# Routing-mix phase of the PEER block: low-half production split between accumulating DMA and VectorE, whole-step one-hot matmuls, and a later activation-table preload

A Trainium2 kernel in raw Bass, reviewed for correctness before it was run.

## The reference

~~~python
import math
import jax
import jax.numpy as jnp
from jax import lax
import numpy as np
D_MODEL = 1024
BATCH = 1
SEQ = 256
DEPTH = 2
CHUNK = 64
HEAD_DIM = 64
BLOCK_Q = 128
EPS = 1e-6
A_HEADS = 8
A_KV_HEADS = 2
WINDOW = 128
WINDOW_CHUNKS = WINDOW // CHUNK
B_HEADS = 8
C_HEADS = 8
N_BRANCHES = 3
A_Q = A_HEADS * HEAD_DIM
A_KV = A_KV_HEADS * HEAD_DIM
B_W = B_HEADS * HEAD_DIM
C_W = C_HEADS * HEAD_DIM
IN_SIZES = (A_Q, A_KV, A_KV, B_W, B_W, B_W, B_HEADS, C_W, C_W, C_W, N_BRANCHES * D_MODEL)
IN_COLS = sum(IN_SIZES)
FORGET_OFF = A_Q + 2 * A_KV + 3 * B_W
PEER_HEADS = 8
PEER_NKEYS = 128
PEER_EXPERTS = PEER_NKEYS * PEER_NKEYS
PEER_DKEY = 128
PEER_TOPK = 16
PEER_BLOCK = 128
ADA_PARTS = 6
kernel_name = "chunk_causal_hybrid_gated_mixers_peer"
def rms_norm(x, g):
    xf = x.astype(jnp.float32)
    y = xf * lax.rsqrt(jnp.mean(xf * xf, axis=-1, keepdims=True) + EPS)
    return (y * g.astype(jnp.float32)).astype(x.dtype)
def alibi_slopes(n_heads):
    return jnp.exp2(-8.0 * (jnp.arange(n_heads, dtype=jnp.float32) + 1.0) / n_heads)
def split_points():
    pts, acc = [], 0
    for s in IN_SIZES[:-1]:
        acc += s
        pts.append(acc)
    return pts
def window_sink_attention(q, k, v, sinks):
    bsz, seq, hq, d = q.shape
    hkv = k.shape[2]
    grp = hq // hkv
    nb = seq // BLOCK_Q
    qb = q.reshape(bsz, nb, BLOCK_Q, hkv, grp, d)
    kb = k.reshape(bsz, nb, BLOCK_Q, hkv, d)
    vb = v.reshape(bsz, nb, BLOCK_Q, hkv, d)
    def band(t):
        prev = jnp.concatenate([jnp.zeros_like(t[:, :1]), t[:, :-1]], axis=1)
        return jnp.concatenate([prev, t], axis=2)
    kband, vband = band(kb), band(vb)
    s = jnp.einsum('bnqhgd,bnkhd->bnhgqk', qb, kband,
                   preferred_element_type=jnp.float32) * (1.0 / math.sqrt(d))
    blk = jnp.arange(nb)[:, None, None]
    qpos = jnp.arange(BLOCK_Q)[None, :, None]
    kpos = jnp.arange(2 * BLOCK_Q)[None, None, :] - BLOCK_Q
    chunk_diff = qpos // CHUNK - ((kpos + BLOCK_Q) // CHUNK - BLOCK_Q // CHUNK)
    mask = (chunk_diff >= 0) & (chunk_diff < WINDOW_CHUNKS) & (blk * BLOCK_Q + kpos >= 0)
    dist = jnp.abs(qpos - kpos)[0].astype(jnp.float32)
    slopes = alibi_slopes(hq).reshape(hkv, grp)
    s = s - slopes[:, :, None, None] * dist
    s = jnp.where(mask[None, :, None, None], s, -jnp.inf)
    sink = sinks.astype(jnp.float32).reshape(hkv, grp)[:, :, None, None]
    m = jnp.maximum(jnp.max(s, axis=-1, keepdims=True), sink)
    p = jnp.exp(s - m)
    p = p / (jnp.sum(p, axis=-1, keepdims=True) + jnp.exp(sink - m))
    o = jnp.einsum('bnhgqk,bnkhd->bnqhgd', p.astype(v.dtype), vband)
    return o.reshape(bsz, seq, hq * d)
def forgetting_attention(q, k, v, log_f):
    bsz, seq, h, d = q.shape
    nb = seq // BLOCK_Q
    cum = jnp.cumsum(log_f, axis=1).transpose(0, 2, 1)
    kpos = jnp.arange(seq)
    scale = 1.0 / math.sqrt(d)
    def block(i):
        start = i * BLOCK_Q
        qi = lax.dynamic_slice_in_dim(q, start, BLOCK_Q, axis=1)
        ci = lax.dynamic_slice_in_dim(cum, start, BLOCK_Q, axis=2)
        s = jnp.einsum('bqhd,bkhd->bhqk', qi, k, preferred_element_type=jnp.float32) * scale
        s = s + ci[..., :, None] - cum[..., None, :]
        qpos = start + jnp.arange(BLOCK_Q)
        s = jnp.where(kpos[None, :] <= qpos[:, None], s, -jnp.inf)
        p = jax.nn.softmax(s, axis=-1)
        return jnp.einsum('bhqk,bkhd->bqhd', p.astype(v.dtype), v)
    o = lax.map(block, jnp.arange(nb))
    return o.transpose(1, 0, 2, 3, 4).reshape(bsz, seq, h * d)
def stick_breaking_attention(q, k, v):
    bsz, seq, h, d = q.shape
    nb = seq // BLOCK_Q
    kpos = jnp.arange(seq)
    scale = 1.0 / math.sqrt(d)
    def block(i):
        start = i * BLOCK_Q
        qi = lax.dynamic_slice_in_dim(q, start, BLOCK_Q, axis=1)
        z = jnp.einsum('bqhd,bkhd->bhqk', qi, k, preferred_element_type=jnp.float32) * scale
        qpos = start + jnp.arange(BLOCK_Q)
        causal = kpos[None, :] < qpos[:, None]
        log_beta = jax.nn.log_sigmoid(z)
        log_rest = jnp.where(causal, jax.nn.log_sigmoid(-z), 0.0)
        tail = lax.cumsum(log_rest, axis=3, reverse=True) - log_rest
        a = jnp.where(causal, jnp.exp(log_beta + tail), 0.0)
        return jnp.einsum('bhqk,bkhd->bqhd', a.astype(v.dtype), v)
    o = lax.map(block, jnp.arange(nb))
    return o.transpose(1, 0, 2, 3, 4).reshape(bsz, seq, h * d)
def parallel_mixers(h, w_in, b_gate, q_norm_a, k_norm_a, sinks, q_norm_b, k_norm_b,
                    b_forget, w_out_a, w_out_b, w_out_c, w_out):
    bsz, seq, _ = h.shape
    proj = h @ w_in
    qa, ka, va, qb, kb, vb, fb, qc, kc, vc, gl = jnp.split(proj, split_points(), axis=-1)
    def heads(t, n):
        return t.reshape(bsz, seq, n, HEAD_DIM)
    ya = window_sink_attention(rms_norm(heads(qa, A_HEADS), q_norm_a),
                               rms_norm(heads(ka, A_KV_HEADS), k_norm_a),
                               heads(va, A_KV_HEADS), sinks)
    log_f = jax.nn.log_sigmoid((fb + b_forget).astype(jnp.float32))
    yb = forgetting_attention(rms_norm(heads(qb, B_HEADS), q_norm_b),
                              rms_norm(heads(kb, B_HEADS), k_norm_b),
                              heads(vb, B_HEADS), log_f)
    yc = stick_breaking_attention(heads(qc, C_HEADS), heads(kc, C_HEADS), heads(vc, C_HEADS))
    gates = jax.nn.sigmoid(gl.reshape(bsz, seq, N_BRANCHES, D_MODEL) + b_gate)
    merged = (gates[:, :, 0] * (ya @ w_out_a)
              + gates[:, :, 1] * (yb @ w_out_b)
              + gates[:, :, 2] * (yc @ w_out_c))
    return merged @ w_out
def peer_ffn(h, w_query, q_norm_peer, sub_keys_1, sub_keys_2, expert_u, expert_v):
    bsz, seq, dm = h.shape
    half = PEER_DKEY // 2
    qr = rms_norm((h @ w_query).reshape(bsz, seq, PEER_HEADS, PEER_DKEY), q_norm_peer)
    s1 = jnp.einsum('bshd,hnd->bshn', qr[..., :half], sub_keys_1, preferred_element_type=jnp.float32)
    s2 = jnp.einsum('bshd,hnd->bshn', qr[..., half:], sub_keys_2, preferred_element_type=jnp.float32)
    v1, i1 = lax.top_k(s1, PEER_TOPK)
    v2, i2 = lax.top_k(s2, PEER_TOPK)
    n_cand = PEER_TOPK * PEER_TOPK
    cand_s = (v1[..., :, None] + v2[..., None, :]).reshape(bsz, seq, PEER_HEADS, n_cand)
    cand_i = (i1[..., :, None] * PEER_NKEYS + i2[..., None, :]).reshape(bsz, seq, PEER_HEADS, n_cand)
    top_s, top_pos = lax.top_k(cand_s, PEER_TOPK)
    idx = jnp.take_along_axis(cand_i, top_pos, axis=-1)
    g = jax.nn.softmax(top_s, axis=-1)
    nb = (bsz * seq) // PEER_BLOCK
    n_sel = PEER_HEADS * PEER_TOPK
    hb = h.reshape(nb, PEER_BLOCK, dm)
    ib = idx.reshape(nb, PEER_BLOCK, n_sel)
    gb = g.reshape(nb, PEER_BLOCK, n_sel)
    def block(args):
        hx, ix, gx = args
        u = jnp.take(expert_u, ix, axis=0)
        act = jax.nn.gelu(jnp.einsum('td,ted->te', hx, u, preferred_element_type=jnp.float32))
        vv = jnp.take(expert_v, ix, axis=0)
        return jnp.einsum('te,ted->td', (gx * act).astype(vv.dtype), vv)
    out = lax.map(block, (hb, ib, gb))
    return out.reshape(bsz, seq, dm).astype(h.dtype)
def setup_inputs(seed: int = 0) -> dict:
    key = jax.random.key(seed)
    ks = jax.random.split(key, 24)
    f32 = jnp.float32
    D, L = D_MODEL, DEPTH
    def nrm(k, shape, scale):
        return jax.random.normal(k, shape, f32) * scale
    col_scale = jnp.ones((IN_COLS,), f32).at[FORGET_OFF:FORGET_OFF + B_HEADS].set(0.1)
    return {
        'x': nrm(ks[0], (BATCH, SEQ, D), 1.0),
        'c': nrm(ks[1], (BATCH, D), 1.0),
        'w_ada': nrm(ks[2], (L, D, ADA_PARTS * D), 0.5 * D ** -0.5),
        'b_ada': nrm(ks[3], (L, ADA_PARTS * D), 0.02),
        'norm1_g': 1.0 + nrm(ks[4], (L, D), 0.02),
        'w_in': nrm(ks[5], (L, D, IN_COLS), D ** -0.5) * col_scale,
        'b_gate': nrm(ks[6], (L, N_BRANCHES, D), 0.02),
        'q_norm_a': 1.0 + nrm(ks[7], (L, HEAD_DIM), 0.02),
        'k_norm_a': 1.0 + nrm(ks[8], (L, HEAD_DIM), 0.02),
        'sinks': nrm(ks[9], (L, A_HEADS), 0.5),
        'q_norm_b': 1.0 + nrm(ks[10], (L, HEAD_DIM), 0.02),
        'k_norm_b': 1.0 + nrm(ks[11], (L, HEAD_DIM), 0.02),
        'b_forget': 2.0 + 4.0 * jax.random.uniform(ks[12], (L, B_HEADS), f32),
        'w_out_a': nrm(ks[13], (L, A_Q, D), A_Q ** -0.5),
        'w_out_b': nrm(ks[14], (L, B_W, D), B_W ** -0.5),
        'w_out_c': nrm(ks[15], (L, C_W, D), C_W ** -0.5),
        'w_out': nrm(ks[16], (L, D, D), D ** -0.5),
        'norm2_g': 1.0 + nrm(ks[17], (L, D), 0.02),
        'w_query': nrm(ks[18], (L, D, PEER_HEADS * PEER_DKEY), D ** -0.5),
        'q_norm_peer': 1.0 + nrm(ks[19], (L, PEER_DKEY), 0.02),
        'sub_keys_1': nrm(ks[20], (L, PEER_HEADS, PEER_NKEYS, PEER_DKEY // 2), (PEER_DKEY // 2) ** -0.5),
        'sub_keys_2': nrm(ks[21], (L, PEER_HEADS, PEER_NKEYS, PEER_DKEY // 2), (PEER_DKEY // 2) ** -0.5),
        'expert_u': nrm(ks[22], (L, PEER_EXPERTS, D), D ** -0.5),
        'expert_v': nrm(ks[23], (L, PEER_EXPERTS, D), 0.5),
    }
def reference(x, c, w_ada, b_ada, norm1_g, w_in, b_gate, q_norm_a, k_norm_a, sinks,
              q_norm_b, k_norm_b, b_forget, w_out_a, w_out_b, w_out_c, w_out, norm2_g,
              w_query, q_norm_peer, sub_keys_1, sub_keys_2, expert_u, expert_v):
    for l in range(DEPTH):
        mod = jax.nn.silu(c) @ w_ada[l] + b_ada[l]
        sh1, sc1, g1, sh2, sc2, g2 = jnp.split(mod[:, None, :], ADA_PARTS, axis=-1)
        h = rms_norm(x, norm1_g[l]) * (1.0 + sc1) + sh1
        x = x + g1 * parallel_mixers(h, w_in[l], b_gate[l], q_norm_a[l], k_norm_a[l], sinks[l],
                                     q_norm_b[l], k_norm_b[l], b_forget[l], w_out_a[l],
                                     w_out_b[l], w_out_c[l], w_out[l])
        h = rms_norm(x, norm2_g[l]) * (1.0 + sc2) + sh2
        x = x + g2 * peer_ffn(h, w_query[l], q_norm_peer[l], sub_keys_1[l], sub_keys_2[l],
                              expert_u[l], expert_v[l])
    return x
_drawn_inputs = setup_inputs
def setup_inputs(seed=0):
    import zlib
    import numpy as np
    out = dict(_drawn_inputs(seed))
    spreads = {}
    factors = {'norm1_g': 5.408,
     'b_gate': 8.0,
     'q_norm_a': 8.0,
     'k_norm_a': 8.0,
     'sinks': 7.264,
     'q_norm_b': 8.0,
     'k_norm_b': 8.0,
     'norm2_g': 3.197,
     'q_norm_peer': 3.22}
    for name, (base, spread) in spreads.items():
        noise = np.random.default_rng([zlib.crc32(name.encode()), seed]).standard_normal(out[name].shape)
        drawn = base * np.exp(spread * noise) if base else spread * noise
        out[name] = jnp.asarray(drawn.astype(out[name].dtype))
    for name, factor in factors.items():
        out[name] = (out[name] * factor).astype(out[name].dtype)
    return out
~~~

## The kernel before

This version passed the check below.

Parts that the change does not touch are left out, as marked.

~~~python
import concourse.bass as bass
from concourse import mybir
from contextlib import ExitStack
DEPTH, SEQ, D = 2, 256, 1024
P = 128
KC = D // P
COLS = SEQ + 2
U_AT = (78, 24)
HD = 64
HEADS = 8
EPS = 1e-6
PEER_HEADS, TOPK, NKEYS = 8, 16, 128
NEG = -1e30
N_QKV = 31
N_GATE = 3 * KC
DENSE = N_QKV + N_GATE
N_IN = DENSE + 1
N_BR = 12
N_OUT = KC
N_QUERY = KC
N_PEER = 2 * NKEYS
EARLY = 96
SCRATCH_AT = 88
EXP_AT = 80
WIDE = EARLY - 4
BLOCKS = WIDE // 4
ADDS = ((BLOCKS + 1) // 2, BLOCKS // 2)
ROUTE_AT = 84
STEPS = NKEYS - EARLY
QUADS = SEQ // 4
STEP_TOK = SEQ // STEPS
GATE_UNIT = 2.0 ** 14
T_BR = N_IN
T_OUT = T_BR + N_BR
T_QUERY = T_OUT + N_OUT
T_PEER = T_QUERY + N_QUERY
T_MIX = T_PEER + EARLY
T_DOWN = T_PEER + NKEYS
TILES = T_PEER + N_PEER
assert TILES == T_DOWN + NKEYS and STEP_TOK == 8
N_ADA = 6 * KC
ADA_FIRST = 2 * KC
ADA_QKV = 3 * KC
ADA_LATE = 3 * KC
ADA_SLOTS = 2
LATE_SLOTS = 4
LATE_AT = 32
MG1, MS2, MC2, MG2, MS1, MC1 = (KC * n for n in range(6))
H_2, H_READY = KC, 2 * KC
HI_MERGED, HI_2, HI_READY = KC, 2 * KC, 3 * KC
M_MIX, M_MERGED, M_2, M_READY = KC, KC + 6, 2 * KC + 6, 3 * KC + 6
RAW = 4
SPLIT = 4
AHEAD = 3
O_BR = DENSE
O_OUT = O_BR + N_BR
O_QUERY = O_OUT + N_OUT
O_PEER = O_QUERY + N_QUERY
OUTS = O_PEER + NKEYS
QA, KA, VA, FG, QB, KB, VB, QC, KCT, VC = 0, 4, 5, 6, 7, 11, 15, 19, 23, 27
NORM_A, SCORE_A, EXP_A, TURN_A, VALUE_A, Y_A = 6, 9, 11, 13, 14, 18
NORM_BQ, NORM_BK = 13, 17
FORGET_AT = 16
SCORE_B, EXP_B, TURN_B, VALUE_B, Y_B = 20, 22, 24, 25, 29
STICK = (28, 33, 38, 43)
SIGMOID = (47, 49)
ADA_AT = (7, 17, 18, 20, 21, 22, 24, 25, 26, 27, 31, 32, 33, 36, 37, 38, 41, 42, 43, 46, 47, 49, 50, 51)
MIX_AT = (KC, 0, 4)
H1_AT = ((0, 1, 2), (3,), (4,), (5,), (6,), (7,), (), ())
N_U = 7
FRONT = tuple((n, 0) for n in range(KC, 2 * KC)) + ((0, 1),) + tuple((n, 0) for n in range(1, KC))
N_TURNED = sum(turned for _, turned in FRONT)
H_AT = ((), (0, 1), (2,), (3,), (4,), (5,), (6, 7), ())
MERGED_AT = (0, 1, 2, 3, 8, 9, 10, 11)
PB_ADA, PG1, PG2, PBG = 0, 48, 56, 64
PQA, PKA, PQB, PKB, PSINK, PBF, PQP, PONE = 88, 89, 90, 91, 93, 101, 102, 103
NPAR = 104
C_ID, C_ONE, C_EPS, C_C, C_PICK = 0, 128, 256, 257, 257 + KC
NCONST = 257 + KC + HEADS
X_BLK, X_TRI, X_CM, X_BT = 0, 128, 256, 640
NMIX = 1024
def trunk(nc, stream, par_dram, const_dram, mix_dram, taba_dram, keys_dram, front_dram, ada_dram, x_dram, out_dram):
    f32, f32r, u32, f16 = mybir.dt.float32, mybir.dt.float32r, mybir.dt.uint32, mybir.dt.float16
    ALU, ACT, AX = mybir.AluOpType, mybir.ActivationFunctionType, mybir.AxisListType
    ctx = ExitStack()
    with ctx:
        def sb(name, shape, dt=f32):
            return ctx.enter_context(nc.sbuf_tensor(name, shape, dt))
        def sem(name):
            return ctx.enter_context(nc.semaphore(name))
# ... lines 91 to 94 left out
        with nc.sbuf_tensor("hot_hi_skip", [P, KC, SEQ], f32), nc.sbuf_tensor("hot_hi", [P, 2, STEP_TOK, NKEYS], f16) as hot_hi:
            pass
        with nc.sbuf_tensor("hot_lo_skip", [P, 2 * KC + 4, SEQ], f32), \
                nc.sbuf_tensor("hot_lo", [P, 2, STEP_TOK, NKEYS], f16) as hot_lo:
# ... lines 99 to 111 left out
        with nc.sbuf_tensor("routes", [P, SEQ], f32r) as routes:
# ... lines 113 to 125 left out
        with nc.sbuf_tensor("u_skip", [P, U_AT[1], SEQ], f32), nc.sbuf_tensor("u2", [P, 2, KC, COLS], f32r) as u2:
            pass
        with nc.sbuf_tensor("u_skip1", [P, U_AT[0], SEQ], f32), nc.sbuf_tensor("u1", [P, 2, KC, COLS], f32r) as u1:
# ... lines 129 to 186 left out
        pj = [ctx.enter_context(nc.psum_tensor(f"pj{i}", [P, 512], f32)) for i in range(2)]
        wk = ctx.enter_context(nc.psum_tensor("wk", [P, 6, 512], f32))
        wkf = wk[:, :, :].rearrange("p b c -> p (b c)")
        F_BANK = (2, 4, 3, 5)
# ... lines 191 to 275 left out
        q_turned = sem("q_turned")
        q_rr = sem("q_rr")
        s_ready = sem("s_ready")
        s_copied = sem("s_copied")
        g_arg = sem("g_arg")
        g_exp = sem("g_exp")
        route_ready = sem("route_ready")
        route_tr = sem("route_tr")
        route_in = sem("route_in")
        hot_a = sem("hot_a")
        hot_used = sem("hot_used")
        lo_base = sem("lo_base")
        lo_added = [sem("lo_added_even"), sem("lo_added_odd")]
        halves_added = [sem("halves_added_even"), sem("halves_added_odd")]
        early_act = sem("early_act")
        g_times = sem("g_times")
        g_free = sem("g_free")
        g_first = sem("g_first")
        act_stored = sem("act_stored")
        w_head = sem("w_head")
        w_rest = sem("w_rest")
        f_half = sem("f_half")
        f_tok = sem("f_tok")
        f_tok2 = sem("f_tok2")
        f_tr = sem("f_tr")
# ... lines 301 to 309 left out
        def _(sp):
            sp.dma_start(const[:, :], const_dram).then_inc(c_loaded, 16)
            sp.dma_start(par_all[:, :, :], par_dram).then_inc(par_loaded, 16)
            for j in range(2):
                sp.dma_start(raw[j][:, :], stream[j]).then_inc(raw_loaded[j], 16)
            for j in range(ADA_FIRST // 2):
                if j == 4:
# ... lines 317 to 319 left out
            for j in range(2, RAW):
                sp.dma_start(raw[j][:, :], stream[j]).then_inc(raw_loaded[j], 16)
            for l in range(DEPTH):
                L0 = l * TILES
                def refill(t, j):
                    sp.wait_ge(lo_done, t + 1)
                    sp.dma_start(raw[j % RAW][:, :], stream[t + RAW]).then_inc(raw_loaded[j % RAW], 16)
                def refills(first, last):
                    with sp.Fori(0, (last - first) // RAW) as i:
# ... lines 329 to 359 left out
                def late_block(i, first, last):
                    for j in range(12):
# ... lines 362 to 366 left out
                        refill(L0 + i * 12 + (T_DOWN + LATE_AT + j), j)
                wait_alone(sp, w_rest, l * NKEYS + (8 + 4 * LATE_SLOTS))
                late(ADA_QKV, 0)
                late(ADA_QKV + 1, 1)
# ... lines 371 to 378 left out
            for j in range(RAW):
                sp.wait_ge(raw_loaded[j], (DEPTH * TILES // RAW + 1) * 16)
            sp.wait_ge(stored, KC // 2 * 16)
        @block.gpsimd
        def _(pool):
            for l in range(DEPTH):
                wait_alone(pool, sq_ready, 2 * KC * l + KC)
                nc.gpsimd.memset(f_rows.bitcast(f32), 0.0).then_inc(f_zero, 1)
                def squared(n, t0):
                    wait_alone(pool, out_free, l * OUTS + (t0 + 4 + 2))
                    nc.gpsimd.tensor_tensor(merged[:, 4 * n:4 * n + 4, :], projT[:, t0:t0 + 4, :], projT[:, t0:t0 + 4, :],
                                            ALU.mult).then_inc(qk_sq2, 1)
                def scaled(br, pair):
                    wait_alone(pool, rden_ready, 8 * l + 4 * br + pair + 1)
                    for b, (c0, c1) in enumerate(((0, 128), (128, 384))):
                        p = prob[:, 2 * pair:2 * pair + 2, c0:c1]
# ... lines 395 to 401 left out
                squared(1, KB)
                for pair in range(4):
                    scaled(1, pair)
                def add_halves(i, even):
                    pool.wait_ge(out_free, l * OUTS + i * 4 + (O_PEER + 4 + 2))
                    pool.dma_start(four_groups(i), four_groups(i + 2), accum_op=ALU.add).then_inc(halves_added[even], 16)
                with pool.Fori(0, BLOCKS // 2) as i:
                    for j in range(2):
                        add_halves(i * 2 + j, j)
                for j in range(BLOCKS // 2 * 2, BLOCKS):
                    add_halves(j, j % 2)
                def added(n):
                    wait_alone(pool, lo_added[n % 2], 16 * (l * (STEPS // 2) + n // 2 + 1))
                    pool.sem_inc(lo_done, 1)
                T0 = l * TILES + T_MIX + AHEAD
                wait_alone(pool, lo_done, T0)
                for n in range(STEPS):
                    j = n + AHEAD
                    pool.wait_ge(lo_base, l * STEPS + n + 1)
                    pool.dma_start(lo[j % SPLIT][:, :], raw[j % RAW][:, :], accum_op=ALU.add).then_inc(lo_added[n % 2], 16)
                    if n:
                        added(n - 1)
                added(STEPS - 1)
        @block.scalar
        def _(act):
            def head(t, j):
                act.wait_ge(raw_loaded[j % RAW], 16 + load_count(t, j))
                act.wait_ge(tile_done, t + 1)
                nc.scalar.activation(hi[j % SPLIT][:, :], raw[j % RAW][:, :], ACT.Copy).then_inc(hi_done, 1)
            def load_count(t, j):
                return (t - (j % RAW)) * (16 // RAW)
            nc.scalar.preload_act_table_set("natural_log_exp_and_others")
            act.wait_ge(c_loaded, 16)
            nc.scalar.activation(c_tmp, c_col, ACT.Exp, scale=-1.0).then_inc(c_exp, 1)
            for j in range(2):
                head(j, j)
            act.wait_ge(c_spread, 1)
            nc.scalar.activation(silu_c[:, :], wkf[:, 2048:3072], ACT.Copy).then_inc(c_row, 1)
            def first_norm(l, link):
                def square_all():
# ... lines 442 to 453 left out
                link(nc.scalar.activation(rstd1, wk[:, 0, 0:SEQ], ACT.Ln, bias=eps, scale=1.0 / D))
                nc.scalar.activation(rstd1, rstd1, ACT.Exp, scale=-0.5).then_inc(rstd_ready, 1)
            def set_link(ins):
                ins.then_inc(act_setup, 1)
# ... lines 458 to 461 left out
            for l in range(DEPTH):
# ... lines 463 to 470 left out
                def second_root():
                    act.wait_ge(ss_ready, 2 * l + 2)
                    link(nc.scalar.activation(rstd2, wk[:, 5, 0:SEQ], ACT.Ln, bias=eps, scale=1.0 / D))
                    nc.scalar.activation(rstd2, rstd2, ACT.Exp, scale=-0.5).then_inc(rstd_ready, 1)
                def norm_head(n, h, k):
                    shift = (MS1, MS2)[n] + k
# ... lines 477 to 482 left out
                def evict(t):
                    for n, t0 in enumerate((VB, VC)):
                        if t == t0 + 3:
                            at = slice(P + 512 * n, P + 512 * (n + 1))
                            act.wait_ge(v_half, 2 * l + n + 1)
                            nc.scalar.activation(vtok[:, 0, at], pj[t0 % 2][:, :], ACT.Copy).then_inc(out_free, 3)
                            act.wait_ge(tile_done, L0 + (t + 1 + SPLIT))
                            nc.scalar.activation(vtok[:, 1, at], pj[(t0 + 1) % 2][:, :], ACT.Copy).then_inc(out_free, 1)
                        if t0 <= t < t0 + 4:
                            return
                    if t < N_U:
                        return
                    act.wait_ge(tile_done, L0 + (t + 1 + SPLIT))
                    if t < N_QKV:
                        nc.scalar.activation(projT[:, t, :], pj[t % 2][:, 0:SEQ], ACT.Identity,
                                             scale=HD ** -0.5 if QC <= t < QC + 4 else 1.0).then_inc(out_free, 1)
                    else:
                        n = t - N_QKV
# ... lines 501 to 503 left out
                def root(n, region, psum, size):
                    act.wait_ge(qk_ss, 3 * l + n + 1)
                    link(nc.scalar.activation(region, psum, ACT.Ln, bias=eps, scale=1.0 / HD))
                    nc.scalar.activation(region, region, ACT.Exp, scale=-0.5).then_inc(qk_rr, 1)
                def weights(br, h):
                    act.wait_ge(negmax, 4 * l + 2 * br + h // 4 + 1)
# ... lines 510 to 610 left out
                def score_copy(h):
                    act.wait_ge(s_ready, 8 * l + h + 1)
                    bank = h % 3 * 2
                    nc.scalar.activation(
                        score.rearrange("p (b h) (n c) -> p b h n c", b=2, n=2)[:, :, h, :, :],
                        wk[:, bank:bank + 2, 0:256].rearrange("p n (b c) -> p b n c", b=2), ACT.Copy).then_inc(s_copied, 1)
                def query_out(k):
                    act.wait_ge(out_free, l * OUTS + (O_QUERY + k + 1 + 2))
# ... lines 619 to 639 left out
                nc.scalar.preload_act_table(ACT.Gelu_apprx_tanh)
                def early_copy(i, j, ahead=True):
                    t = L0 + i * 4 + (T_PEER + j)
                    if ahead:
                        head(t + AHEAD, j + AHEAD)
                    act.wait_ge(tile_done, t + 1 + SPLIT)
                    halves = pj[(j + 1) % 2][:, :].rearrange("p (n s) -> p n s", n=2)
                    nc.scalar.activation(half_slots(i, j), halves, ACT.Copy).then_inc(out_free, 1)
                def early_gelu(i, odd, pairs):
                    act.wait_ge(halves_added[odd], 16 * (l * ADDS[odd]) + pairs * 16 + 16)
# ... lines 650 to 660 left out
                E = EXP_AT // 4
                nc.scalar.preload_act_table_set("natural_log_exp_and_others")
                act.wait_ge(q_turned, 4 * l + 4)
                link(nc.scalar.activation(q_root.rearrange("p (b r n) -> p r b n", b=2, r=2),
                                          wk[:, 4, :].rearrange("p (r b n w) -> p r b n w", r=2, b=2, n=4)[:, :, :, :, 0],
                                          ACT.Ln, bias=eps, scale=1.0 / P))
                nc.scalar.activation(q_root, q_root, ACT.Exp, scale=-0.5).then_inc(q_rr, 1)
                early_copy(E, 0)
                act.wait_ge(g_arg, l + 1)
# ... lines 670 to 679 left out
                for j in range(4):
                    t = L0 + T_PEER + WIDE + j
                    head(t + AHEAD, j + AHEAD)
                    act.wait_ge(tile_done, t + 1 + SPLIT)
                    nc.scalar.activation(arena[:, WIDE + j, :], pj[(j + 1) % 2][:, 0:SEQ],
                                         ACT.Gelu_apprx_tanh).then_inc(out_free, 1)
                early_gelu(BLOCKS - 1, (BLOCKS - 1) % 2, (BLOCKS - 1) // 2)
                def copy_g(n):
                    act.wait_ge(g_times, l * STEPS + (n + 3))
                    nc.scalar.activation(
                        step_tokens(n)[:, EARLY + n:NKEYS, :, :], step_weights(n)[:, EARLY + n:NKEYS, :, :],
                        ACT.Copy).then_inc(g_free, 1)
                def activate(n):
                    act.wait_ge(tile_done, L0 + (T_MIX + n + 1 + SPLIT))
                    met = (n + 1) * STEP_TOK
                    if met < SEQ:
                        nc.scalar.activation(arena[:, EARLY + n, met:SEQ], pj[(n + 1) % 2][:, met:SEQ], ACT.Gelu_apprx_tanh)
                    nc.scalar.activation(pj[(n + 1) % 2][:, 0:met], pj[(n + 1) % 2][:, 0:met], ACT.Gelu_apprx_tanh)\
                        .then_inc(act_stored, 1)
                for n in range(STEPS):
                    head(L0 + (T_MIX + n + AHEAD), n + AHEAD)
                    nc.scalar.activation(lo[(n + AHEAD) % SPLIT][:, :], raw[(n + AHEAD) % RAW][:, :], ACT.Copy, scale=-1.0)\
                        .then_inc(lo_base, 1)
                    if n:
                        copy_g(n - 1)
                        activate(n - 1)
                def w_heads(n, s):
                    nc.scalar.activation(w_hi[:, s, :], group_of(n), ACT.Copy).then_inc(w_head, 1)
                act.wait_ge(g_first, 2 * l + 1)
                for n in range(3):
                    w_heads(n, n)
                copy_g(STEPS - 1)
                activate(STEPS - 1)
                nc.scalar.preload_act_table_set("natural_log_exp_and_others")
                with act.Fori(0, NKEYS // 4 - 1) as i:
                    for j in range(4):
                        t = L0 + i * 4 + (T_DOWN + j)
                        head(t + AHEAD, j + AHEAD)
                        act.wait_ge(tile_done, t + SPLIT)
                        w_heads(i * 4 + (j + 3), (j + 3) % 4)
                t = L0 + TILES - 4
                head(t + AHEAD, AHEAD)
                act.wait_ge(tile_done, t + SPLIT)
                w_heads(NKEYS - 1, 3)
                for j in range(1, 4):
                    head(t + j + AHEAD, j + AHEAD)
                act.wait_ge(f_half, l + 1)
                nc.scalar.activation(ftok[:, 1, 0:512], wk[:, 4, :], ACT.Copy, scale=1.0 / GATE_UNIT).then_inc(f_tok2, 1)
                act.wait_ge(tile_done, L0 + TILES + SPLIT)
                for b in range(2):
                    nc.scalar.activation(ftok[:, b, 512:1024], wk[:, 3 + 2 * b, :], ACT.Copy, scale=1.0 / GATE_UNIT)\
                        .then_inc(f_tok2, 1)
                if l + 1 < DEPTH:
                    first_norm(l + 1, link)
        @block.vector
        def _(dve):
            setup = [0]
            def slink(ins):
                ins.then_inc(setup_step, 1)
                setup[0] += 1
                dve.wait_ge(setup_step, setup[0])
            def rest_of(t, j):
                dve.wait_ge(hi_done, t + 1)
                nc.vector.tensor_tensor(lo[j % SPLIT][:, :], raw[j % RAW][:, :], hi[j % SPLIT][:, :].bitcast(f32),
                                        ALU.subtract).then_inc(lo_done, 1)
            def modulate(tile, col, used):
                nc.vector.scalar_tensor_tensor(tile, tile, 1.0, silu_c[:, :], ALU.mult, ALU.mult, accum_out=col)\
                    .then_inc(used, 1)
            dve.wait_ge(c_loaded, 16)
            dve.wait_ge(c_exp, 1)
            slink(nc.vector.tensor_scalar(c_tmp, c_tmp, 1.0, None, ALU.add))
            slink(nc.vector.reciprocal(c_tmp, c_tmp))
            nc.vector.tensor_tensor(c_silu, c_col, c_tmp, ALU.mult).then_inc(c_ready, 1)
            dve.sem_inc(arena_free, 1)
            dve.sem_inc(x_ready, KC)
            for j in range(2):
                rest_of(j, j)
            nc.vector.tensor_copy(picks[:, :], const[:, C_PICK:C_PICK + HEADS])
            nc.vector.tensor_tensor_scan(iota, ones, ones, -1.0, ALU.mult, ALU.add)
            def scales(l, link):
                par = par_all[:, l, :]
                link(nc.vector.tensor_tensor(mod[:, MC1:MC1 + KC], mod[:, MC1:MC1 + KC], par[:, MC1:MC1 + KC], ALU.add))
                nc.vector.scalar_tensor_tensor(amp[:, 0, :], mod[:, MC1:MC1 + KC], 1.0, par[:, PG1:PG1 + KC],
                                               ALU.add, ALU.mult).then_inc(amp_ready, 1)
                for n, g in ((0, PQA), (1, PQB)):
                    link(nc.vector.tensor_scalar(gain[:, n:n + 1], par[:, g:g + 1], HD ** -0.5, None, ALU.mult))
# ... lines 766 to 799 left out
            for l in range(DEPTH):
# ... lines 801 to 811 left out
                def norm_rest(n, h, k):
                    shift = (MS1, MS2)[n] + k
                    dve.wait_ge(h_hi, l * HI_READY + ((0, HI_2)[n] + k + 1))
                    nc.vector.scalar_tensor_tensor(mov_lo[:, k, :], h[:, k, :], mod[:, shift:shift + 1],
                                                   mov_hi[:, k, :].bitcast(f32), ALU.add,
                                                   ALU.subtract).then_inc(mov_ready, 1)
                def u_scaled(t):
                    dve.wait_ge(tile_done, L0 + (t + 1 + SPLIT))
                    nc.vector.tensor_tensor(projT[:, t, :], pj[t % 2][:, 0:SEQ], rstd1, ALU.mult)
                    nc.vector.tensor_copy(cols[:, t, :], pj[t % 2][:, SEQ:COLS]).then_inc(out_free, 1)
# ... lines 822 to 839 left out
                def maxima(br, g):
                    def half(a):
                        return a.rearrange("p (b h) -> p b h", b=2)[:, :, 4 * g:4 * g + 4]
                    dve.wait_ge(score_read, 16 * l + 8 * br + 4 * g + 4)
# ... lines 844 to 1061 left out
                for u in range(17):
# ... lines 1063 to 1077 left out
                    if done is not None:
                        dve.wait_ge(dve_step, add)
                        top = step(nc.vector.max(ts[:, 0:8], cand))
                    if halves:
# ... lines 1082 to 1154 left out
                    nc.vector.tensor_scalar(gate_hi[:, b * P:(b + 1) * P, :], turned(2, b), GATE_UNIT, None,
                                            ALU.mult).then_inc(route_in, 1)
                for b in range(2):
                    dve.wait_ge(route_in, 8 * l + 4 + b + 1)
                    nc.vector.scalar_tensor_tensor(gate_lo[:, b * P:(b + 1) * P, :], turned(2, b), GATE_UNIT,
                                                   gate_hi[:, b * P:(b + 1) * P, :], ALU.mult, ALU.subtract).then_inc(route_in, 1)
                def tokens_of(pair, n):
                    return pair[:, n * STEP_TOK:(n + 1) * STEP_TOK, :].unsqueeze(2).to_broadcast([P, STEP_TOK, NKEYS // 2, 2])
                def in_twos(hots):
                    return hots.rearrange("p t (i o) -> p t i o", o=2)
                def one_hots(n):
                    if n >= 2:
                        dve.wait_ge(hot_used, l * QUADS + 2 * n - 2)
                    numbers = iota.rearrange("p (i o) -> p i o", o=2).unsqueeze(1).to_broadcast([P, STEP_TOK, NKEYS // 2, 2])
                    columns = step(nc.vector.tensor_tensor(in_twos(hot_lo[:, n % 2, :, :]), numbers, tokens_of(idx2T, n),
                                                           ALU.is_equal))
                    nc.vector.tensor_tensor(in_twos(hot_rows[:, n % 2, :, :]), numbers, tokens_of(idx1T, n), ALU.is_equal)
                    return columns
                def gated_hots(n, made):
                    dve.wait_ge(dve_step, made)
                    columns = in_twos(hot_lo[:, n % 2, :, :])
                    nc.vector.tensor_tensor(in_twos(hot_hi[:, n % 2, :, :]), columns, tokens_of(gate_hi, n), ALU.mult)
                    nc.vector.tensor_tensor(columns, columns, tokens_of(gate_lo, n), ALU.mult).then_inc(hot_a, 1)
                def times_g(n, first=0, last=None, done=g_times):
                    dve.wait_ge(hot_used, l * QUADS + (2 * n + 2))
                    groups = slice(first, EARLY + n if last is None else last)
                    a = step_tokens(n)[:, groups, :, :]
                    nc.vector.tensor_tensor(a, step_weights(n)[:, groups, :, :], a, ALU.mult).then_inc(done, 1)
                def times_act(n):
                    dve.wait_ge(act_stored, l * STEPS + (n + 1))
                    met = (n + 1) * STEP_TOK
                    g = arena[:, EARLY + n, 0:met]
                    nc.vector.tensor_tensor(g, pj[(n + 1) % 2][:, 0:met], g, ALU.mult).then_inc(out_free, 1)
                split_early(EARLY - 4 - early[0])
                wait_alone(dve, route_in, 8 * l + 8)
                for n in range(2):
                    columns = one_hots(n)
                    split_early(2)
                    gated_hots(n, columns)
                assert early[0] == EARLY
                dve.wait_ge(out_free, l * OUTS + (O_PEER + EARLY + 2))
                dve.wait_ge(early_act, (l + 1) * BLOCKS)
                for n in range(STEPS):
                    if 1 < n + 1 < STEPS:
                        columns = one_hots(n + 1)
                    if n:
                        times_g(n - 1)
                    if 1 < n + 1 < STEPS:
                        gated_hots(n + 1, columns)
                    if n:
                        times_act(n - 1)
                times_g(STEPS - 1, 0, 3, g_first)
                times_g(STEPS - 1, 3, 64, g_first)
                def w_rests(n, s, done):
                    dve.wait_ge(w_head, l * NKEYS + done)
                    nc.vector.tensor_tensor(w_lo[:, s, :], group_of(n), w_hi[:, s, :].bitcast(f32),
                                            ALU.subtract).then_inc(w_rest, 1)
                w_rests(0, 0, 1)
                times_g(STEPS - 1, 64)
                for n in range(1, 3):
                    w_rests(n, n, n + 1)
                times_act(STEPS - 1)
                def down_group(i, j):
                    rest_of(L0 + i * 4 + (T_DOWN + j + AHEAD), j + AHEAD)
                    w_rests(i * 4 + (j + 3), (j + 3) % 4, i * 4 + (j + 4))
                dve.wait_ge(lo_done, L0 + T_DOWN + AHEAD)
                with dve.Fori(0, LATE_AT // 4) as i:
                    for j in range(4):
                        down_group(i, j)
                with dve.Fori(0, ADA_LATE // 4) as i:
                    for j in range(12):
                        down_group(i * 3 + (LATE_AT // 4 + j // 4), j % 4)
                        if j % 3 == 2:
                            k = j // 3
# ... lines 1229 to 1246 left out
                for k in range(KC):
                    if k % 2 == 0:
                        dve.wait_ge(f_tr, 4 * l + k // 2 + 1)
                    nc.vector.scalar_tensor_tensor(
                        x[:, k, :], wk[:, F_BANK[k // 2], (k % 2) * SEQ:(k % 2 + 1) * SEQ],
                        mod[:, MG2 + k:MG2 + k + 1], x[:, k, :], ALU.mult, ALU.add).then_inc(x_ready, 1)
                if l + 1 < DEPTH:
                    for k in range(KC):
# ... lines 1255 to 1258 left out
        def _(pe):
# ... lines 1260 to 1282 left out
            for l in range(DEPTH):
# ... lines 1284 to 1289 left out
                def project_u(t, j, o, bank, u, ready, between={}):
                    pe.wait_ge(lo_done, t + 1)
                    pe.wait_ge(out_free, l * OUTS + o + 1)
                    for k in range(KC):
# ... lines 1294 to 1299 left out
                def project_wide(t, j, o, bank, chunks=None, between=None):
                    pe.wait_ge(lo_done, t + 1)
                    pe.wait_ge(out_free, l * OUTS + o + 1)
                    both = pj[bank][:, :].rearrange("p (n s) -> p n s", n=2)
# ... lines 1304 to 1312 left out
                def project(t, j, o, bank, chunks=None, at=range(KC), between=None, between_at=KC // 2):
                    pe.wait_ge(lo_done, t + 1)
                    pe.wait_ge(out_free, l * OUTS + o + 1)
                    for k in range(KC):
# ... lines 1317 to 1466 left out
                for t in range(2):
                    pe.wait_ge(lo_done, L0 + t + 1)
                    pe.wait_ge(out_free, l * OUTS + t + 1)
                for k in range(KC):
                    pe.wait_ge(u_ready, 2 * KC * l + k + 1)
                    for t in range(2):
                        last = product(pj[t][:, 0:COLS], *chunk(t, k), u1[:, 0, k, :], u1[:, 1, k, :], k == 0, k == KC - 1)
                        if k == KC - 1:
                            last.then_inc(tile_done, 1)
                for t in range(2, N_U):
                    early_pieces(t)
                    project_u(L0 + t, t, t, t % 2, u1, None).then_inc(tile_done, 1)
                for t in range(N_U, DENSE):
                    early_pieces(t)
                    group = [t0 for t0 in (VB, VC) if t0 <= t < t0 + 4]
                    if group:
                        project_v(t, group[0], lambda: late_pieces(t)).then_inc(tile_done, 1)
                    else:
                        project(L0 + t, t, t, t % 2, None if t > N_U else 0, between=lambda: late_pieces(t))\
                            .then_inc(tile_done, 2 if t == DENSE - 1 else 1)
                for n in range(N_BR):
                    br, j = n // 4, n % 4
                    pe.wait_ge(mov_ready, l * M_READY + (M_MIX + 2 * br + 2))
                    pe.wait_ge(lo_done, L0 + (T_BR + n + 1))
                    pe.wait_ge(out_free, l * OUTS + (O_BR + n + 1))
                    for o in range(2):
                        for k in range(4):
                            last = product(pj[(j + 1) % 2][:, o * SEQ:(o + 1) * SEQ], *chunk(j, 4 * o + k),
                                           mov_hi[:, MIX_AT[br] + k, :], mov_lo[:, MIX_AT[br] + k, :], k == 0, k == 3)
                    last.then_inc(tile_done, 1)
                for half in (range(6), range(6, KC)):
                    for t in range(2):
                        if half[0] == 0:
                            pe.wait_ge(lo_done, L0 + (T_OUT + t + 1))
                            pe.wait_ge(out_free, l * OUTS + (O_OUT + t + 1))
                        for k in half:
# ... lines 1503 to 1506 left out
                        if half[-1] == KC - 1:
                            last.then_inc(tile_done, 1)
                for k in range(2, N_OUT):
                    project(L0 + (T_OUT + k), k, O_OUT + k, (k + 1) % 2, None, MERGED_AT).then_inc(tile_done, 1)
                def key_scores(h):
                    if h == 0:
# ... lines 1513 to 1528 left out
                for k in range(N_QUERY):
                    project_u(L0 + (T_QUERY + k), k, O_QUERY + k, (k + 1) % 2, u2, None if k else 2 * KC * l + KC,
                              between=key_pieces(k)).then_inc(tile_done, 1)
                    if k == 0:
                        pe.wait_ge(sq_sum, (KC - 1) * (l + 1))
                        pe.matmul(wk[:, 5, 0:SEQ], ones, sq2[:, 0, :], start=True, stop=True).then_inc(ss_ready, 1)
                def last_scores():
                    key_scores(N_QUERY - 1)
# ... lines 1537 to 1548 left out
                def early_tile(j, between=None):
                    project_wide(L0 + (T_PEER + j), j, O_PEER + j, (j + 1) % 2, None if j else M_2, between)\
                        .then_inc(tile_done, 1)
                early_tile(0, last_scores)
                early_tile(1)
                early_tile(2, turn_sums)
                early_tile(3)
                with pe.Fori(1, ROUTE_AT // 4) as i:
                    for j in range(4):
                        project_wide(L0 + i * 4 + (T_PEER + j), j, i * 4 + (O_PEER + j), (j + 1) % 2).then_inc(tile_done, 1)
                pe.wait_ge(route_ready, l + 1)
                pe.wait_ge(s_copied, 8 * l + 8)
                tsf = top_s.rearrange("p u k -> p (u k)")
                for n, src in enumerate((idx_tok[:, 0, :], idx_tok[:, 1, :], tsf)):
                    for b in range(2):
                        pe.transpose(wk[:, 2 * n + b, 0:P], src[:, b * P:(b + 1) * P], ident).then_inc(route_tr, 1)
                for j in range(EARLY - ROUTE_AT):
                    (project_wide if ROUTE_AT + j < WIDE else project)(L0 + (T_PEER + ROUTE_AT + j), j, O_PEER + ROUTE_AT + j, (j + 1) % 2).then_inc(tile_done, 1)
                wait_alone(pe, route_in, 8 * l + 8)
                def tokens(i, j, half):
                    quad = 2 * j + half
                    if half == 0:
                        pe.wait_ge(g_times, l * STEPS + i * 4 + (j + 1))
                        pe.wait_ge(g_free, l * STEPS + i * 4 + (j + 1))
                        pe.wait_ge(hot_a, l * STEPS + i * 4 + (j + 1))
                    for r in range(4):
                        out = wk[:, 2 + quad % 4, r * NKEYS:(r + 1) * NKEYS]
                        rows = hot_rows[:, j % 2, half * 4 + r, :]
                        pe.matmul(out, rows, hot_hi[:, j % 2, half * 4 + r, :], start=True, stop=False)
                        last = pe.matmul(out, rows, hot_lo[:, j % 2, half * 4 + r, :], start=False, stop=True)
                    last.then_inc(hot_used, 1)
                with pe.Fori(0, STEPS // 4) as i:
                    for j in range(4):
                        tokens(i, j, 0)
                        pe.wait_ge(lo_done, L0 + i * 4 + (T_MIX + j + 1))
                        pe.wait_ge(out_free, l * OUTS + i * 4 + (O_PEER + EARLY + j + 1))
                        for k in range(KC):
                            if k == KC // 2:
                                tokens(i, j, 1)
                            last = product(pj[(j + 1) % 2][:, 0:SEQ], *chunk(j, k), mov_hi[:, k, :], mov_lo[:, k, :],
                                           k == 0, k == KC - 1)
                        last.then_inc(tile_done, 1)
                def down(t, j, n, s, first_group=False, last_group=False):
                    pe.wait_ge(lo_done, t + 1)
                    pe.wait_ge(w_rest, l * NKEYS + n + 1)
                    vh, vl = hi[j % SPLIT], lo[j % SPLIT]
                    for n in range(4):
                        if first_group and n == 2:
                            pe.wait_ge(g_times, (l + 1) * STEPS + 2)
                            pe.wait_ge(g_free, (l + 1) * STEPS + 2)
                        b, e = (n % 2, n // 2) if last_group else (n // 2, n % 2)
                        wh, wl = w_hi[:, s, b * P:(b + 1) * P], w_lo[:, s, b * P:(b + 1) * P]
                        last = product(wk[:, 2 + 2 * b + e, :], wh, wl, vh[:, e * 512:(e + 1) * 512],
                                       vl[:, e * 512:(e + 1) * 512], first_group, last_group)
                        if last_group and n == 1:
                            last.then_inc(f_half, 1)
                    last.then_inc(tile_done, 1)
                pe.wait_ge(g_times, (l + 1) * STEPS + 1)
                pe.wait_ge(g_free, (l + 1) * STEPS + 1)
                for j in range(4):
                    down(L0 + (T_DOWN + j), j, j, j, first_group=j == 0)
# ... lines 1610 to 1704 left out
def kernel(**inputs):
# ... lines 1706 to 1710 left out
    args = [nc.dram_tensor("in_" + n, a.shape, mybir.dt.float32, kind="ExternalInput").ap() for n, a in arrays.items()]
    out = nc.dram_tensor("out", (P, KC, SEQ), mybir.dt.float32, kind="ExternalOutput").ap()
# ... lines 1713 to 1717 left out
~~~

## The change

In the 32 mixed steps, every eighth weight tile now gets its low half from a VectorE subtraction instead of a negated ScalarE copy plus an accumulating DMA, which takes load off ScalarE and the GpSimd queue. GpSimd still publishes every tile on `lo_done` in order, and it learns of the VectorE tiles through a new semaphore `lo_made`. The eight one-hot token products of a step are issued together, with one `hot_used` increment per step. The switch back to the log/exp activation table moves 16 tiles into the down projection, away from its start.

~~~diff
--- before.py
+++ after.py
@@ -26,9 +26,10 @@
 BLOCKS = WIDE // 4
 ADDS = ((BLOCKS + 1) // 2, BLOCKS // 2)
 ROUTE_AT = 84
 STEPS = NKEYS - EARLY
-QUADS = SEQ // 4
+VECTOR_LOWS = tuple(range(7, STEPS, 8))
+DMA_LOWS = tuple(n for n in range(STEPS) if n not in VECTOR_LOWS)
 STEP_TOK = SEQ // STEPS
 GATE_UNIT = 2.0 ** 14
 T_BR = N_IN
 T_OUT = T_BR + N_BR
@@ -44,8 +45,9 @@
 ADA_LATE = 3 * KC
 ADA_SLOTS = 2
 LATE_SLOTS = 4
 LATE_AT = 32
+TABLE_AT = 16
 MG1, MS2, MC2, MG2, MS1, MC1 = (KC * n for n in range(6))
 H_2, H_READY = KC, 2 * KC
 HI_MERGED, HI_2, HI_READY = KC, 2 * KC, 3 * KC
 M_MIX, M_MERGED, M_2, M_READY = KC, KC + 6, 2 * KC + 6, 3 * KC + 6
@@ -284,8 +286,9 @@
         route_in = sem("route_in")
         hot_a = sem("hot_a")
         hot_used = sem("hot_used")
         lo_base = sem("lo_base")
+        lo_made = sem("lo_made")
         lo_added = [sem("lo_added_even"), sem("lo_added_odd")]
         halves_added = [sem("halves_added_even"), sem("halves_added_odd")]
         early_act = sem("early_act")
         g_times = sem("g_times")
@@ -410,16 +413,22 @@
                         add_halves(i * 2 + j, j)
                 for j in range(BLOCKS // 2 * 2, BLOCKS):
                     add_halves(j, j % 2)
                 def added(n):
-                    wait_alone(pool, lo_added[n % 2], 16 * (l * (STEPS // 2) + n // 2 + 1))
+                    if n in VECTOR_LOWS:
+                        wait_alone(pool, lo_made, l * len(VECTOR_LOWS) + VECTOR_LOWS.index(n) + 1)
+                    else:
+                        m = DMA_LOWS.index(n)
+                        wait_alone(pool, lo_added[m % 2], 16 * (l * len(DMA_LOWS[m % 2::2]) + m // 2 + 1))
                     pool.sem_inc(lo_done, 1)
                 T0 = l * TILES + T_MIX + AHEAD
                 wait_alone(pool, lo_done, T0)
                 for n in range(STEPS):
                     j = n + AHEAD
-                    pool.wait_ge(lo_base, l * STEPS + n + 1)
-                    pool.dma_start(lo[j % SPLIT][:, :], raw[j % RAW][:, :], accum_op=ALU.add).then_inc(lo_added[n % 2], 16)
+                    if n in DMA_LOWS:
+                        m = DMA_LOWS.index(n)
+                        pool.wait_ge(lo_base, l * len(DMA_LOWS) + m + 1)
+                        pool.dma_start(lo[j % SPLIT][:, :], raw[j % RAW][:, :], accum_op=ALU.add).then_inc(lo_added[m % 2], 16)
                     if n:
                         added(n - 1)
                 added(STEPS - 1)
         @block.scalar
@@ -697,10 +706,11 @@
                     nc.scalar.activation(pj[(n + 1) % 2][:, 0:met], pj[(n + 1) % 2][:, 0:met], ACT.Gelu_apprx_tanh)\
                         .then_inc(act_stored, 1)
                 for n in range(STEPS):
                     head(L0 + (T_MIX + n + AHEAD), n + AHEAD)
-                    nc.scalar.activation(lo[(n + AHEAD) % SPLIT][:, :], raw[(n + AHEAD) % RAW][:, :], ACT.Copy, scale=-1.0)\
-                        .then_inc(lo_base, 1)
+                    if n in DMA_LOWS:
+                        nc.scalar.activation(lo[(n + AHEAD) % SPLIT][:, :], raw[(n + AHEAD) % RAW][:, :], ACT.Copy, scale=-1.0)\
+                            .then_inc(lo_base, 1)
                     if n:
                         copy_g(n - 1)
                         activate(n - 1)
                 def w_heads(n, s):
@@ -709,15 +719,20 @@
                 for n in range(3):
                     w_heads(n, n)
                 copy_g(STEPS - 1)
                 activate(STEPS - 1)
+                def down_heads(i, j):
+                    t = L0 + i * 4 + (T_DOWN + j)
+                    head(t + AHEAD, j + AHEAD)
+                    act.wait_ge(tile_done, t + SPLIT)
+                    w_heads(i * 4 + (j + 3), (j + 3) % 4)
+                with act.Fori(0, TABLE_AT // 4) as i:
+                    for j in range(4):
+                        down_heads(i, j)
                 nc.scalar.preload_act_table_set("natural_log_exp_and_others")
-                with act.Fori(0, NKEYS // 4 - 1) as i:
+                with act.Fori(TABLE_AT // 4, NKEYS // 4 - 1) as i:
                     for j in range(4):
-                        t = L0 + i * 4 + (T_DOWN + j)
-                        head(t + AHEAD, j + AHEAD)
-                        act.wait_ge(tile_done, t + SPLIT)
-                        w_heads(i * 4 + (j + 3), (j + 3) % 4)
+                        down_heads(i, j)
                 t = L0 + TILES - 4
                 head(t + AHEAD, AHEAD)
                 act.wait_ge(tile_done, t + SPLIT)
                 w_heads(NKEYS - 1, 3)
@@ -737,12 +752,12 @@
             def slink(ins):
                 ins.then_inc(setup_step, 1)
                 setup[0] += 1
                 dve.wait_ge(setup_step, setup[0])
-            def rest_of(t, j):
+            def rest_of(t, j, made=lo_done):
                 dve.wait_ge(hi_done, t + 1)
                 nc.vector.tensor_tensor(lo[j % SPLIT][:, :], raw[j % RAW][:, :], hi[j % SPLIT][:, :].bitcast(f32),
-                                        ALU.subtract).then_inc(lo_done, 1)
+                                        ALU.subtract).then_inc(made, 1)
             def modulate(tile, col, used):
                 nc.vector.scalar_tensor_tensor(tile, tile, 1.0, silu_c[:, :], ALU.mult, ALU.mult, accum_out=col)\
                     .then_inc(used, 1)
             dve.wait_ge(c_loaded, 16)
@@ -1163,9 +1178,9 @@
                 def in_twos(hots):
                     return hots.rearrange("p t (i o) -> p t i o", o=2)
                 def one_hots(n):
                     if n >= 2:
-                        dve.wait_ge(hot_used, l * QUADS + 2 * n - 2)
+                        dve.wait_ge(hot_used, l * STEPS + n - 1)
                     numbers = iota.rearrange("p (i o) -> p i o", o=2).unsqueeze(1).to_broadcast([P, STEP_TOK, NKEYS // 2, 2])
                     columns = step(nc.vector.tensor_tensor(in_twos(hot_lo[:, n % 2, :, :]), numbers, tokens_of(idx2T, n),
                                                            ALU.is_equal))
                     nc.vector.tensor_tensor(in_twos(hot_rows[:, n % 2, :, :]), numbers, tokens_of(idx1T, n), ALU.is_equal)
@@ -1175,9 +1190,9 @@
                     columns = in_twos(hot_lo[:, n % 2, :, :])
                     nc.vector.tensor_tensor(in_twos(hot_hi[:, n % 2, :, :]), columns, tokens_of(gate_hi, n), ALU.mult)
                     nc.vector.tensor_tensor(columns, columns, tokens_of(gate_lo, n), ALU.mult).then_inc(hot_a, 1)
                 def times_g(n, first=0, last=None, done=g_times):
-                    dve.wait_ge(hot_used, l * QUADS + (2 * n + 2))
+                    dve.wait_ge(hot_used, l * STEPS + n + 1)
                     groups = slice(first, EARLY + n if last is None else last)
                     a = step_tokens(n)[:, groups, :, :]
                     nc.vector.tensor_tensor(a, step_weights(n)[:, groups, :, :], a, ALU.mult).then_inc(done, 1)
                 def times_act(n):
@@ -1202,8 +1217,10 @@
                     if 1 < n + 1 < STEPS:
                         gated_hots(n + 1, columns)
                     if n:
                         times_act(n - 1)
+                    if n in VECTOR_LOWS and n < STEPS - 1:
+                        rest_of(L0 + (T_MIX + AHEAD + n), n + AHEAD, lo_made)
                 times_g(STEPS - 1, 0, 3, g_first)
                 times_g(STEPS - 1, 3, 64, g_first)
                 def w_rests(n, s, done):
                     dve.wait_ge(w_head, l * NKEYS + done)
@@ -1212,8 +1229,9 @@
                 w_rests(0, 0, 1)
                 times_g(STEPS - 1, 64)
                 for n in range(1, 3):
                     w_rests(n, n, n + 1)
+                rest_of(L0 + (T_MIX + AHEAD + STEPS - 1), STEPS - 1 + AHEAD, lo_made)
                 times_act(STEPS - 1)
                 def down_group(i, j):
                     rest_of(L0 + i * 4 + (T_DOWN + j + AHEAD), j + AHEAD)
                     w_rests(i * 4 + (j + 3), (j + 3) % 4, i * 4 + (j + 4))
@@ -1564,28 +1582,24 @@
                         pe.transpose(wk[:, 2 * n + b, 0:P], src[:, b * P:(b + 1) * P], ident).then_inc(route_tr, 1)
                 for j in range(EARLY - ROUTE_AT):
                     (project_wide if ROUTE_AT + j < WIDE else project)(L0 + (T_PEER + ROUTE_AT + j), j, O_PEER + ROUTE_AT + j, (j + 1) % 2).then_inc(tile_done, 1)
                 wait_alone(pe, route_in, 8 * l + 8)
-                def tokens(i, j, half):
-                    quad = 2 * j + half
-                    if half == 0:
-                        pe.wait_ge(g_times, l * STEPS + i * 4 + (j + 1))
-                        pe.wait_ge(g_free, l * STEPS + i * 4 + (j + 1))
-                        pe.wait_ge(hot_a, l * STEPS + i * 4 + (j + 1))
-                    for r in range(4):
-                        out = wk[:, 2 + quad % 4, r * NKEYS:(r + 1) * NKEYS]
-                        rows = hot_rows[:, j % 2, half * 4 + r, :]
-                        pe.matmul(out, rows, hot_hi[:, j % 2, half * 4 + r, :], start=True, stop=False)
-                        last = pe.matmul(out, rows, hot_lo[:, j % 2, half * 4 + r, :], start=False, stop=True)
+                def tokens(i, j):
+                    pe.wait_ge(g_times, l * STEPS + i * 4 + (j + 1))
+                    pe.wait_ge(g_free, l * STEPS + i * 4 + (j + 1))
+                    pe.wait_ge(hot_a, l * STEPS + i * 4 + (j + 1))
+                    for r in range(STEP_TOK):
+                        out = wk[:, 2 + j % 2 * 2 + r // 4, r % 4 * NKEYS:(r % 4 + 1) * NKEYS]
+                        rows = hot_rows[:, j % 2, r, :]
+                        pe.matmul(out, rows, hot_hi[:, j % 2, r, :], start=True, stop=False)
+                        last = pe.matmul(out, rows, hot_lo[:, j % 2, r, :], start=False, stop=True)
                     last.then_inc(hot_used, 1)
                 with pe.Fori(0, STEPS // 4) as i:
                     for j in range(4):
-                        tokens(i, j, 0)
+                        tokens(i, j)
                         pe.wait_ge(lo_done, L0 + i * 4 + (T_MIX + j + 1))
                         pe.wait_ge(out_free, l * OUTS + i * 4 + (O_PEER + EARLY + j + 1))
                         for k in range(KC):
-                            if k == KC // 2:
-                                tokens(i, j, 1)
                             last = product(pj[(j + 1) % 2][:, 0:SEQ], *chunk(j, k), mov_hi[:, k, :], mov_lo[:, k, :],
                                            k == 0, k == KC - 1)
                         last.then_inc(tile_done, 1)
                 def down(t, j, n, s, first_group=False, last_group=False):
~~~

## The check

The check is the build for the chip, then a run in the instruction-level simulator with its race detector on. The run must end, and the outputs must be finite and agree with the reference within bounds. The ways it can end:

A. it passes
B. a data race: two accesses to the same memory (SBUF, PSUM or DRAM) that nothing orders, a PSUM bank conflict among them
C. a semaphore race: a wait that different increments can meet, or an increment or clear that is not ordered with a wait and can change what the wait sees
D. deadlock or hang: instructions wait on each other for ever, whether the build finds the cycle, the simulator stops, or the run times out
E. NaN or inf turns up in an output or on the way
F. wrong values: finite, but they differ from the reference by more than the check allows
G. a read of memory that was never written or still holds another tile's data, or an access out of bounds
H. the build refuses the kernel: no space, an operand or instruction that the hardware rules do not allow, or a check of the builder such as low-precision accumulation
I. the chip stops the program with an error

## The review, before the run

Constants: `STEPS` is 32, `VECTOR_LOWS` is (7, 15, 23, 31), and `DMA_LOWS` has 28 entries, 14 of each parity of `m`.

**Low-half handoff (least trusted).**
- ScalarE increments `lo_base` 28 times per layer. GpSimd waits for `l * len(DMA_LOWS) + m + 1`, and the last step that uses it is n=30 with m=27. The counts match.
- `lo_added[m % 2]` gets 14 increments of 16 per layer on each side, and the wait base is `16 * (l * 14 + m // 2 + 1)`.
- Here two DMAs on one `lo_added` semaphore must not overlap, because each wait counts one DMA at a time, and the gaps are where that could break. Around n=7, n=6 issues m=6, n=7 issues nothing and waits for m=6, and n=8 issues m=7. Then n=9 issues m=8 and waits for m=7. Each DMA `m` is issued only after `m-2` has been waited for, so a partial count cannot meet a wait.
- `lo_made` has one producer and one waiter, with 4 increments per layer against `l * 4 + index + 1`.
- `lo_done` has only GpSimd as producer during this phase, because the subtraction passes `lo_made`. VectorE resumes incrementing it only after `dve.wait_ge(lo_done, L0 + T_DOWN + AHEAD)`, which is T_MIX+35 and equals T0+32.

**Slot reuse.**
- At step n, `rest_of` writes `lo[(n+3)%4]`, last read by mix tile n-1. `head` waits for `tile_done` at t+1, which means tile n-1 is complete. VectorE then waits for `hi_done`, so the order is transitive, as in the older uses of `rest_of`.
- The raw refill waits for `lo_done`. That follows `lo_made`, so both the ScalarE and VectorE reads precede it.
- The next ScalarE write to the same `lo` slot follows `lo_made`, `lo_done`, PE and `tile_done`.

**Deadlock.**
- At n=7 VectorE has already passed `times_act(6)`, which needs `activate(6)`. That comes after `head(7)` on ScalarE, so `rest_of(7)` finds its operand ready.
- GpSimd first waits for the base of step 8, which needs mix tile 7 and therefore `lo_done` of T_MIX+8. By then `added(6)` has published T_MIX+10.
- The last tile (T_DOWN+2) is subtracted after `w_rests(2)`. Those waits need `w_heads`, whose inputs are `g_first` and mix tiles up to 30. None needs `added(31)`. PE needs that publication only at the third `down` tile.

**One-hot matmuls.**
- The old bank `2 + (2j + half) % 4` equals the new `2 + j % 2 * 2 + r // 4`, and the column `r % 4` and the row index also match.
- Start/stop pairs are adjacent, so a later `start` in the bank clears no open group.
- `hot_used` now rises 32 per layer. `times_g(n)` waits for n+1 and `one_hots(n)` for n-1, exactly half the old 2n+2 and 2n-2. The final increment sits on the last of sixteen matmuls, which complete in order.
- `tokens(n)` still waits for `g_times`, `g_free` and `hot_a` at n+1 before touching banks last used by n-2. Issuing the second half earlier removes its dependence on the tile's `lo_done` and `out_free`, and adds none.
- `QUADS` is gone. Both visible waits that used it were updated. A use in an omitted line would stop the build, and nothing shown suggests one.

**ScalarE loops and table.**
- The ranges 0 to 4 and 4 to 31 cover the same 31 iterations, with the loop value carried through, and PE already uses a nonzero loop start.
- The first 16 tiles run only `ACT.Copy` under the gelu table. `copy_g`, `early_copy` and the first `w_heads` already did that. The Trainium skill's page on ScalarE says that copy is in every set. The log/exp set is loaded before `first_norm` needs it.

**Numerics.** The DMA path gives raw plus the negated rounded copy. The VectorE path gives raw minus `hi`, the same split used for all other tiles. Dtypes are unchanged.

**Space.** The change adds one semaphore and no buffer.

Chances: A 91%, B 2%, C 2%, D 2%, E 0.3%, F 1%, G 0.5%, H 1%, I 0.2%.

Forecast: A

## The result

The version passed the check. It also gave the right result on a Trainium2 chip.

## Which parts matter

Each of these was run through the same check:

- the change without its part at lines 1568 to 1587 (from `def tokens(i, j, half):`) of the kernel before: failed with a data race ("RaceCondition: Single-core race (core 0) / WRITE(hot_lo) without proper synchronization with prior op READ(hot_lo) which is PE instruction #3768, but this WRITE is only synchronized with PE instructions through #3754. / Prior Instruction I-11857 :  PE Matmult out=[dt.float32@wk_set+1536:[[3072, 128], [1, 128]]] in=[dt.float16@hot_lo_set+512:[[2048, 128], [1, 128]], dt.float16@hot_rows_set+512:[[2048, 128], [1, 128]]] start_tensor_calc=False stop_tensor_calc=True tile_size=(128, 128) tile_position=(0, 0) ")

## Why

**One-hot products and `hot_used`.** This is the only place where a run above decides.
- PE now increments `hot_used` once per step, on the last of eight products. That gives 32 per layer in place of 64.
- VectorE's two waits were halved to match: `l * STEPS + n - 1` in `one_hots`, and `l * STEPS + n + 1` in `times_g`.
- Slot `n % 2` was last read by step n-2, whose increment brings the count to n-1. `one_hots(n)` therefore starts after the last read.

The run without the PE part kept two increments per step under the new waits.
- `one_hots(2)` in layer 0 then waits for 1, which the first half of step 0 already supplies.
- It overwrites slot 0 of `hot_lo` while the second half still has to read it.
- The report fits. `hot_lo_set+512` is slot 0, row 4, and `wk_set+1536` is bank 3, so the read is the first `hot_lo` product of a second half.
- The gap from #3754 to #3768 is 14. Four chunks of three matmuls plus the two matmuls of one token make 14, if the waits between are not counted and `product` issues three. Its body is in left-out lines.

The opposite slip, new `tokens` under the old waits, was not run. In code order, VectorE stands at the wait in `one_hots(3)`, ahead of `times_g(1)` and `gated_hots(3)`. PE stands at the waits that open `tokens(3)`, ahead of that step's `hot_used` increment. VectorE would wait for 4 where PE has supplied at most 3, and PE would wait first for the `g_times` that `times_g(1)` gives (if that semaphore starts at 2, as the n+3 in `copy_g` implies), then for the `hot_a` that `gated_hots(3)` gives. That is a deadlock.

The banks do not move: `2 + j % 2 * 2 + r // 4` gives the old pairs, 2 and 3, then 4 and 5.

**Parity of the accumulating DMAs.** The semaphore index is now the rank `m` in `DMA_LOWS`, 14 DMAs on each side. DMA `m` is issued only after `m-2` has been waited for, so two DMAs never share a semaphore in flight. Keeping the old `n % 2` and `n // 2 + 1` would hang (not run). All four VectorE steps are odd, so step 9 would want five odd increments when only steps 1, 3, 5 and 9 supply any.

**One publisher of `lo_done`.** `rest_of(..., lo_made)` signals GpSimd, and `added` raises `lo_done` in tile order. With the default `made=lo_done`, VectorE at step 7 could raise the count while DMA 6 was still landing, since nothing orders the two. PE could then read an unfinished `lo` (not run).

**Slot reuse in `lo`.** VectorE's write waits for `hi_done`. ScalarE raises that after `act.wait_ge(tile_done, t + 1)`, which is the end of the tile that last read the slot. In the other direction, `lo_made`, `lo_done`, PE and `tile_done` lie between VectorE's write and the next one.

**The last VectorE tile.** Step 31 produces tile T_DOWN+2. PE needs it at the third `down` tile. `rest_of` stands before `times_act(STEPS - 1)` and before VectorE's wait for `L0 + T_DOWN + AHEAD`, which counts that tile. Putting it after that wait would make VectorE wait for its own result (not run).

**Activation table.** The sixteen tiles before the moved preload run only `ACT.Copy`. `first_norm` still comes after the preload.

**Not settled.** Only the PE part was left out in a run. The `lo_made` handoff, the parity split and the table move rest on reading, together with the pass of the whole change. No time was shown, so nothing says whether the change is faster.

## On a chip

The result states that this version also gave the right result on a Trainium2 chip, so the pass is not left to the simulator alone. That one result does not measure how much slack the new orderings have; nothing shown covers repeated runs. For the moved table load in particular, the Trainium skill's page "ScalarE: Activation LUTs" says that a function missing from the active set writes wrong values without a fault, so a right chip result is consistent with copies running under the gelu table. The same page says that the compiler back end normally adds a load before an activation that needs one, so the result alone does not prove it.

## The review in hindsight

The forecast was right. The step that the run above bears on was the comparison of both ends of `hot_used`: "`times_g(n)` waits for n+1 and `one_hots(n)` for n-1, exactly half the old 2n+2 and 2n-2", set beside one increment per step. The run with the PE part left out broke exactly that pairing and raced on `hot_lo`.

The low-half handoff was named as least trusted, and its counts hold when worked again: 28 on `lo_base`, 14 on each `lo_added`, 4 on `lo_made`, and `T_MIX+35` for VectorE's resume. No run above tests that choice of weakest place. The review closed the `hot_used` counts by arithmetic but did not say what a mismatch would do: too many increments give a race, too few a deadlock. It has no real flaw beyond that.

## What to carry to other kernels

When a change alters how often a semaphore is incremented, list every wait on it and restate each in the new unit. The run with only the waits converted let a writer in half a step early and raced.

When some items leave a stream of DMAs that alternates between two semaphores, recount by rank within the remaining DMAs, and check that each DMA has been waited for before the next one on its semaphore is issued. The Trainium skill's page "DMA: Bandwidth & Descriptors" says that two DMAs in flight on one semaphore can satisfy a wait before the first has landed.
